# A change to a kernel

A Trainium2 kernel in raw Bass. Each change is traced through the code before it is run; then its result is given, and at the end why.

## The inputs

From the reference program:

~~~python
D_MODEL = 1024
BATCH = 1
SEQ = 256
DEPTH = 2
GRID_W = 64
CTX_LEN = 256
EPS = 1e-6
GLA_HEADS = 4
GLA_DV = D_MODEL // 2 // GLA_HEADS
GLA_DK = GLA_DV // 2
GLA_RANK = 16
GLA_NORMALIZER = 16.0
GLA_CHUNK = 64
CONV_CH = D_MODEL // 2
CONV_WIDTH = 31
ATT_HEAD_DIM = 128
ATT_HEADS = D_MODEL // ATT_HEAD_DIM
ATT_KV_HEADS = max(1, ATT_HEADS // 4)
ATT_BLOCK = 128
ROPE_THETA = 10000.0
MOE_GROUPS = 4
MOE_EXPERTS_PER_GROUP = 4
MOE_EXPERTS = MOE_GROUPS * MOE_EXPERTS_PER_GROUP
MOE_TOP_K = 2
MOE_HIDDEN = D_MODEL // 2
N_EVEN = (DEPTH + 1) // 2
N_ODD = DEPTH // 2
EVEN_SPLITS = [GLA_HEADS * GLA_DK, GLA_HEADS * GLA_DK, GLA_HEADS * GLA_DV, GLA_HEADS * GLA_DV,
               GLA_RANK, GLA_RANK, CONV_CH, CONV_CH]
EVEN_IN = int(sum(EVEN_SPLITS))
EVEN_MIX = GLA_HEADS * GLA_DV + CONV_CH
ODD_IN = (ATT_HEADS + 2 * ATT_KV_HEADS) * ATT_HEAD_DIM
ODD_MIX = ATT_HEADS * ATT_HEAD_DIM
kernel_name = "hybrid_gla_conv_gqa_hmoe_dit"
~~~

The reference program's inputs, by name, type and shape:

~~~text
x: float32 [1, 256, 1024]
c: float32 [1, 1024]
ctx: float32 [1, 256, 1024]
c_ctx: float32 [1024]
ada_w: float32 [2, 1024, 6144]
ada_b: float32 [2, 6144]
even_w_in: float32 [1, 1024, 2592]
even_dec_w_f: float32 [1, 16, 256]
even_dec_b_f: float32 [1, 256]
even_dec_w_b: float32 [1, 16, 256]
even_dec_b_b: float32 [1, 256]
even_gla_norm_g: float32 [1, 128]
even_conv_w: float32 [1, 31, 1, 512]
even_conv_b: float32 [1, 512]
even_conv_norm_g: float32 [1, 512]
even_conv_norm_b: float32 [1, 512]
even_w_out: float32 [1, 1024, 1024]
odd_w_in: float32 [1, 1024, 1536]
odd_q_norm_g: float32 [1, 128]
odd_k_norm_g: float32 [1, 128]
odd_w_out: float32 [1, 1024, 1024]
moe_w_group: float32 [2, 1024, 4]
moe_b_group: float32 [2, 4]
moe_w_router: float32 [2, 1024, 4, 4]
moe_b_router: float32 [2, 4, 4]
moe_w_gate: float32 [2, 16, 1024, 512]
moe_w_up: float32 [2, 16, 1024, 512]
moe_w_down: float32 [2, 16, 512, 1024]
final_norm_g: float32 [1024]
~~~

## The kernel

This version passes the check below. Parts that the changes do not touch are left out, as marked.

~~~python
from contextlib import ExitStack
import numpy as np
import concourse.bass as bass
from concourse import mybir
ALU = mybir.AluOpType
ACT = mybir.ActivationFunctionType
F32 = mybir.dt.float32
I32 = mybir.dt.int32
U32 = mybir.dt.uint32
AX_X = mybir.AxisListType.X
P = 128
D = 1024
KC = D // P
NT = 4
NLAT = 2
# ... lines 16 to 24 left out
NEXP, EPG = 16, 4
HID = 512
HC = HID // P
CAP = (96, 64)
MAXOV = 10
assert max((2 * n * P - 2) // cap for n, cap in zip((NT, NLAT), CAP)) == MAXOV
NTL = NEXP + MAXOV + 1
NE = (NEXP + 1, NEXP)
EPS = 1e-6
NO_TOKEN = 2 * NT * P
# ... lines 35 to 38 left out
C_EPS, C_W4, C_E, C_OVI, C_TOK, C_SEL = 896, 897, 901, 917, 933, 937
# ... lines 40 to 42 left out
C_END = C_SUM + NEXP + EPG
A_Q, A_K, A_V, A_R, A_U, A_MIX = 0, 1024, 2048, 4096, 6144, 6144 + NPT * 2 * SEG
A_END = A_MIX + 4096
M_H2, M_XG, M_XT, M_HID, M_HT, M_Y, M_SM = 0, 2048, 4096, 6144, 7168, 8192, 10240
# ... lines 47 to 109 left out
    after = range(len(freed), len(freed) + 3)
    return [slot[b] for b in freed] + [k % SLOTS for k in after], [nth[b] for b in freed]
def hybrid_dit(nc, A, out):
# ... lines 113 to 116 left out
    with ctx:
# ... lines 118 to 120 left out
        def sem(name):
            if name not in sems:
                sems[name] = ctx.enter_context(nc.semaphore(name))
            return sems[name]
# ... lines 125 to 130 left out
        cst = sb("cst", [P, C_END])
# ... lines 132 to 137 left out
        ps = ctx.enter_context(nc.psum_tensor("ps", [P, 8, 512], F32))
# ... lines 139 to 144 left out
        def view(o, *dims):
            n = int(np.prod(dims))
            v = ar[:, o:o + n]
            if len(dims) == 2:
                v = v.rearrange("p (a b) -> p a b", a=dims[0])
            if len(dims) == 3:
                v = v.rearrange("p (a b c) -> p a b c", a=dims[0], b=dims[1])
            return v
# ... lines 153 to 175 left out
        h2s, xg, xgT = view(M_H2, 2, D), view(M_XG, 2, D), view(M_XT, 2, KC, P)
        hid, hidT, yb = view(M_HID, 2, HID), view(M_HT, 2, HC, P), view(M_Y, 2, D)
        yg = [hflat[:, 0:2048].rearrange("p (k n) -> p k n", k=2), modrow, view(M_XT, 2, D), view(M_HID, 2, D)]
        last_mix = view(M_H2, 3, 512)
        q_tok, kv_tok = view(O_Q, 2, D), view(O_KV, NT, 512)
        qhT, khT = view(O_QT, HEADS, 256), view(O_KT, KV, 512)
        prob, probT = view(O_P, 2, 512), view(O_PT, 2, NT, 256)
        ohT = view(O_O, HEADS, 256)
        rt = view(O_PT, 4, 512)
# ... lines 185 to 192 left out
        R = {k: small(NT * n) for k, n in dict(
            gm=1, ge=4, gx=4, gs=1, pg=1, eq=4, sc=4, mx=1, ohg=4, el=4, m1=1, oh1=4, e2=4, m2=1,
            oh2=4, dd=1, ex=1, dn=1, rd=1, M12=32, MM=20, t12=32, lower=32,
# ... lines 196 to 198 left out
        tile_hot = small(2 * NT * NTL)
        slot_hot = view(M_Y, 2 * NT, P)
        last_hot = small(NT * CAP[0]).rearrange("p (j n) -> p j n", j=NT)
        last_w, not_now = small(2 * NT), small(2 * NT)
        logitsT = view(M_Y + 2 * NT * P, 512)
        w1, w2 = sm[:, 0:4], sm[:, 4:8]
        key_rows, key_diag = view(M_H2, 8, P), view(M_H2 + 8 * P, 8, P)
        half = 2 * NLAT * NTL
        assert half + NTL + 9 <= 2 * NT * NTL
        slot_col, key_cols = tile_hot[:, half:half + NTL], tile_hot[:, half + NTL:half + NTL + 8]
# ... lines 209 to 215 stand in the diff
        idx = sm[:, 24:24 + NTL].bitcast(I32)
        idxc = sm[:, 24 + NTL:26 + NTL].bitcast(I32)
        ov_n = sm[0:1, 53:54].bitcast(I32)
        ov_e = sm[0:1, 54:54 + MAXOV].bitcast(I32)
        assert 26 + NTL <= 53 and 54 + MAXOV <= 64
# ... lines 221 to 247 left out
                eng.wait_ge(sem("block_used"), at["ein", 0, kind] + 1)
# ... lines 249 to 254 left out
                eng.wait_ge(sem("block_used"), at["oin", 0, {"kv": 2, "q0": 0, "q1": 1}[OUNITS[u][0]]] + 1)
# ... lines 256 to 261 left out
                eng.wait_ge(sem("block_used"), at["eout" if l == 0 else "oout", 0, h] + 1)
            else:
                eng.wait_ge(sem("res_ps"), (0 if l == 0 else 2 * (NT - 1)) + (n - 1) * h + j + 1)
        def wait_expert(eng, kind, l, e):
            if isinstance(e, int):
# ... lines 267 to 270 left out
                eng.wait_ge(sem("block_used"), at[kind, l, e] + 1)
            else:
                eng.wait_ge(sem("block_used"), 3 * e + (at[kind, l, 2] - 5))
# ... lines 274 to 276 left out
        def xgt_copy(l, p, k):
            n = CAP[l]
# ... lines 279 to 283 left out
        IDX_BANK = (0, 3)
# ... lines 285 to 291 left out
        def store_y(tile, p, done):
            to = y_rows.rearrange("(t s) n -> t s n", s=CAP[0])[tile, :, :]
            nc.scalar.dma_start(to[:, 0:768], yb[0:CAP[0], p, 0:768]).then_inc(done, 16)
            nc.scalar.dma_start(to[:, 768:D].rearrange("(g q) n -> q g n", g=3),
                                yb[CAP[0]:P, p, 0:768].rearrange("q (g n) -> q g n", g=3)).then_inc(done, 16)
# ... lines 297 to 303 stand in the diff
            return (2 * (s // 3) + r) if l == 0 else s // 3
        MOD_AT = {(0, 0): (0, 4, 0), (0, 1): (KC * 4, 8, 2), (1, 0): (KC * 12, 12, 0), (1, 1): (KC * 12, 12, 6)}
        def mod(l, w, scale, c, r):
# ... lines 307 to 315 left out
        def xn_of(k):
            return view(O_O, 2, D) if k == 2 else xn
        def turn_bank(l, j):
            return 4 + 2 * (j % 2) if l == 0 else 4
        NORM = {(0, 0): (0, NT), (0, 1): (1, NT), (1, 0): (2, NT), (1, 1): (3, NLAT)}
        MS = {0: 1, 1: 2, 2: 2 + NT, 3: 5 + 2 * NT}
        MS_HEADS = 2 + 2 * NT
        MS_END = 5 + 2 * NT + NLAT
        SQBASE = {0: 0, 1: NT, 2: 2 * NT, 3: 3 * NT}
        NBASE = {1: 0, 2: NT, 3: 2 * NT}
        @block.sync
        def _(sp):
# ... lines 328 to 353 left out
                    sp.wait_ge(sem("block_used"), k - SLOTS + 1)
# ... lines 355 to 357 left out
            sp.dma_start(cst[:, :], A["consts"]).then_inc(sem("consts_in"), 16)
# ... lines 359 to 367 left out
                        sp.wait_ge(sem("block_used"), i0 + k - SLOTS + 1 + SLOTS * t)
# ... lines 369 to 387 left out
                            sp.wait_ge(sem("block_used"), i0 + k - SLOTS + 1)
# ... lines 389 to 403 left out
            sp.wait_ge(sem("out_stored"), 16 * NLAT)
        @block.tensor
        def _(pe):
            def mm(o, l, r, start=True, stop=True):
                return nc.tensor.matmul(o, l, r, start=start, stop=stop)
# ... lines 409 to 421 left out
                m.then_inc(sem("block_used"), 1)
            def ada_turn(g, bank):
                pe.wait_ge(sem("ada_added"), 2 * g + 2)
                w = 2 * ADA_GROUPS[g][2]
                for c in range(KC):
                    dims = modrow_of(g)[:, c * P:(c + 1) * P] if g == 0 else modrow_of(g)[:, c::KC]
                    m = mm(ps[:, bank, w * c:w * c + w], dims, cst[:, C_SEL:C_SEL + w])
                m.then_inc(sem("mod_cols"), 1)
            def gate_broadcast(l, s):
                col = C_SEL + 2 * (s - ADA_GROUPS[l + 1][1])
                for r in ((0, 1) if l == 0 else (0,)):
# ... lines 433 to 439 stand in the diff
                pe.wait_ge(sem("silu_ready"), 1)
                pe.wait_ge(sem("consts_in"), 16)
# ... lines 442 to 455 left out
            def odd_rows_turned(j):
                q = NBASE[2] + j
                pe.wait_ge(sem("xn_ready"), q + 1)
                for h in range(2):
                    pe.wait_ge(sem("hT_act" if h == 0 else "hT_dve"), q)
                    for cc in range(4):
                        m = nc.tensor.transpose(ps[:, 2 + h, cc * P:(cc + 1) * P], xn_of(2)[:, j % 2, 4 * h + cc::KC], ident)
                    m.then_inc(sem("xnT"), 1)
            def rows_turned(l, j):
                k = NORM[l, 1][0]
                q = NBASE[k] + j
                pe.wait_ge(sem("xn_ready"), q + 1)
                if l == 0 and j == 0:
                    pe.wait_ge(sem("gate_taken"), 8)
                for h in range(2):
                    if l == 1 and j >= 1:
                        pe.wait_ge(sem("hT_act" if h == 0 else "hT_dve"), q)
                    elif j >= 2:
                        pe.wait_ge(sem("hT_act" if h == 0 else "hT_dve"), q - 1)
# ... lines 475 to 478 left out
            def logits(l, j):
                q = NBASE[NORM[l, 1][0]] + j
                pe.wait_ge(sem("hT_act"), q + 1)
                pe.wait_ge(sem("hT_dve"), q + 1)
# ... lines 483 to 506 left out
            def gate_lines():
                pe.wait_ge(sem("z_ready"), 2)
                pe.wait_ge(sem("par_taken"), 1)
                for j in range(NT):
                    mm(ps[:, 4 + j, :], z_all[:, j * P:(j + 1) * P], dec_w).then_inc(sem("gate_lin"), 1)
# ... lines 512 to 544 left out
                m.then_inc(sem("block_used" if n == 3 else "proj"), 1)
# ... lines 546 to 664 left out
            def out_proj(l, blocks, operand, n_tiles, base):
                for h in range(2):
                    i = blocks[h]
                    arrived(pe, i)
                    for j in range(n_tiles):
                        u = n_tiles * h + j
                        if u >= 4:
                            pe.wait_ge(sem("res_taken"), base + u - 3)
                        for c in range(KC):
                            m = mm(ps[:, u % 4, :], operand(c, j), blk(i)[:, c, :], c == 0, c == KC - 1)
                        m.then_inc(sem("block_used" if j == n_tiles - 1 else "res_ps"), 1)
                        if h == 1:
                            beside_out(l, j)
            def even_out():
                pe.wait_ge(sem("conv_ready"), NPT)
                pe.wait_ge(sem("gate_taken"), 4)
                i = at["eout", 0, 0]
                arrived(pe, i)
                for c in (4, 5, 6, 7, 0, 1, 2, 3):
                    if c == 0:
                        gate_broadcast(0, 5)
# ... lines 686 to 691 left out
                            m.then_inc(sem("block_used" if j == NT - 1 else "res_ps"), 1)
# ... lines 693 to 696 left out
                for j in range(NT):
                    pe.wait_ge(sem("res_taken"), j + 1)
                    for c in range(KC):
                        m = mm(ps[:, j, :], mix[:, c, j * P:(j + 1) * P], blk(i)[:, c, :], c == 0, c == KC - 1)
                    m.then_inc(sem("block_used" if j == NT - 1 else "res_ps"), 1)
                    beside_out(0, j)
            def rows_and_router(l):
                n = NORM[l, 1][1]
# ... lines 705 to 715 stand in the diff
                    for j in tiles:
                        m = mm(ps[:, 1, 32 * j:32 * j + 20], logitsT[:, j * P:(j + 1) * P], cst[:, C_SUM:C_SUM + 20])
                    return m
                def residual_placed(j):
                    for h in range(2):
                        nc.tensor.matmul(acc(j, h), ident, x[:, j, h * 512:(h + 1) * 512], start=True, stop=False,
                                         skip_group_check=True)
# ... lines 723 to 737 stand in the diff
                M = R["MM"]
                end = 256 + 16 * (n + 1)
                for d in range(n + 1):
# ... lines 741 to 758 stand in the diff
                    bank, o = (3 + c // 4, (c % 4) * n) if l == 0 else (2, c * n)
                    m = nc.tensor.transpose(ps[:, bank, o:o + n], xg[0:n, p, c * P:(c + 1) * P], ident[0:n, 0:n])
                return m
            def do_product(l, p, up, w):
                bank = 1 if up else 0
                for c in range(KC):
                    if l == 0:
                        for g in range(3):
                            m = mm(ps[32 * g:32 * g + 32, bank, 0:3 * P], xgT[:, p, c, 32 * g:32 * g + 32],
# ... lines 768 to 774 left out
                    for g in range(2):
                        m = mm(ps[64 * g:64 * g + 64, bank, 0:256], xgT[:, p, c, 0:64],
# ... lines 777 to 786 left out
            def do_down(l, p, w):
                if l == 0:
                    def tokens(g, c):
                        return hidT[:, p, c, 32 * g:32 * g + 32] if c < 3 else hidT[:, p, g, 96:128]
                    for c in range(HC):
                        for g in range(3):
                            mm(ps[32 * g:32 * g + 32, 5, :], tokens(g, c), w[:, c, 0:512], c == 0, c == HC - 1)
# ... lines 794 to 797 left out
                    for c in range(HC):
                        for g in range(3):
                            mm(ps[32 * g:32 * g + 32, 6, 0:256], tokens(g, c), w[:, c, 512:768], c == 0, c == HC - 1)
                        m = mm(ps[96:128, 6, 0:256], tokens(2, c), w[:, c, 768:D], c == 0, c == HC - 1)
                    return m
                for c in range(HC):
                    for h in range(2):
                        m = mm(ps[64 * h:64 * h + 64, Y_BANK, :], hidT[:, p, c % 2, 64 * (c // 2):64 * (c // 2) + 64],
# ... lines 806 to 812 stand in the diff
                               j == 0, j == NLAT - 1)
                m.then_inc(sem("xgT_ps"), 1)
            def xt(l, e, p):
                pe.wait_ge(sem(f"xg_in{p}"), 16 * (XGB[l][p] + 1 - l * (1 - p)) + 8 * (e - p))
                if not (isinstance(e, int) and e == 0 and l == 0):
                    pe.wait_ge(sem("xgT_act"), EB[l] + e)
                    pe.wait_ge(sem("xgT_dve"), e if l == 0 else EB[1])
                if l == 1:
                    if not (isinstance(e, int) and e < 2):
# ... lines 822 to 824 left out
            def gate_up(l, e, p, i, t, up):
# ... lines 826 to 830 left out
                if not (isinstance(e, int) and e == 0 and l == 0):
                    pe.wait_ge(sem("hid_ready" if up else "silu_done"), EB[l] + e)
                do_product(l, p, up, blk(i)).then_inc(sem("block_used"), 1)
            def hidden_t(l, e, p):
                pe.wait_ge(sem("hid_ready"), EB[l] + e + 1)
                if not (isinstance(e, int) and e == 0 and l == 0):
                    pe.wait_ge(sem("hidT_ready"), EB[l] + e)
                do_hidden_t(l, p).then_inc(sem("hidT_ps"), 1)
            def down(l, e, p, i, t):
                pe.wait_ge(sem(f"block_in{SLOT[i]}"), 16 * NTH[i] + 16 * t)
                pe.wait_ge(sem("hidT_ready"), EB[l] + e + 1)
                if not (isinstance(e, int) and e == 0):
# ... lines 843 to 846 left out
                do_down(l, p, wd).then_inc(sem("block_used"), 1)
# ... lines 848 to 856 left out
            def key_spread():
                pe.wait_ge(sem("mix_src"), 2)
                pe.wait_ge(sem("hid_ready"), EB[1] + 1)
                mm(ps[:, 1, :], ones, key_diag[:, 0:4, :].rearrange("p a b -> p (a b)"))
                mm(ps[:, 3, :], ones, key_diag[:, 4:8, :].rearrange("p a b -> p (a b)")).then_inc(sem("mix_src_ps"), 1)
            def last_turned():
                pe.wait_ge(sem("mix_src"), 1)
                for j in range(NT):
                    nc.tensor.transpose(ps[0:96, 7, j * P:(j + 1) * P], last_hot[:, j, 0:96], ident)
                    for g, b in enumerate((7, 5, 6)):
                        m = mm(ps[96:P, b, j * P:(j + 1) * P], last_hot[:, j, 32 * g:32 * g + 32], ident)
                m.then_inc(sem("mix_src_ps"), 1)
            def mix_rows(j):
# ... lines 870 to 875 left out
                mm(ps[:, b, :], last_mix[0:96, 0, cols], yb[0:96, 0, 0:512])
                mm(ps[:, b + 1, 0:256], last_mix[0:96, 0, cols], yb[0:96, 0, 512:768])
                for g in range(3):
                    m = mm(ps[:, b + 1, 256:512], last_mix[96:P, g, cols], yb[96:P, 0, 256 * g:256 * g + 256], g == 0, g == 2)
                m.then_inc(sem("mixed"), 1)
            def experts(l):
# ... lines 882 to 888 stand in the diff
                    last_turned()
                else:
                    key_spread()
                def step(e, p, i, t, last=False):
                    gate_up(l, e, p, i, t, False)
                    if isinstance(e, int) and e == 1:
# ... lines 895 to 955 left out
            def odd_mixer():
# ... lines 957 to 959 left out
                for u, (kind, j) in enumerate(OUNITS):
                    if kind == "kv":
                        pe.wait_ge(sem("hT_act"), NBASE[2] + j + 1)
                        pe.wait_ge(sem("hT_dve"), NBASE[2] + j + 1)
# ... lines 964 to 970 left out
                    m.then_inc(sem("block_used" if oproj_last(u) else "oproj"), 1)
# ... lines 972 to 992 left out
                def score(u):
# ... lines 994 to 996 left out
                    mm(ps[:, u % 3, :], qhT[:, h, j * P:(j + 1) * P], khT[:, h // 4, :]).then_inc(sem("score_ps"), 1)
# ... lines 998 to 1033 left out
        def _(act):
            chain = [0]
            def link(ins):
                chain[0] += 1
                ins.then_inc(sem("act_chain"), 1)
                act.wait_ge(sem("act_chain"), chain[0])
            A_ = nc.scalar.activation
            def gates(l, sections=(2, 5)):
                for s in sections:
                    for r in ((0, 1) if l == 0 else (0,)):
                        for h in range(2):
                            act.wait_ge(sem("gate_rows"), gate_unit(l, s, r, h) + 1)
                            to, bank = gb[:, gate_slot(l, s, r), h * 512:(h + 1) * 512], GATE_BANK[l, s][h]
                            if (l, s) == (1, 5):
                                A_(gb[64 * h:64 * h + 64, 1, 0:512], ps[64 * h:64 * h + 64, bank, :], ACT.Copy)\
                                    .then_inc(sem("gate_taken"), 1)
                            else:
                                A_(to, ps[:, bank, :], ACT.Copy).then_inc(sem("gate_taken"), 1)
            def mod_taken(g, bank):
                act.wait_ge(sem("mod_cols"), g + 1)
                o, w = MOD_AT[ADA_GROUPS[g][0], (0, 1, 0)[g]][:2]
                A_(modT[:, o:o + KC * w], ps[:, bank, 0:KC * w], ACT.Copy).then_inc(sem("mod_taken"), 1)
# ... lines 1056 to 1076 left out
            def modulated(l, w, j, bank):
                q = NBASE[NORM[l, w][0]] + j
                act.wait_ge(sem("xnT"), 2 * q + 1)
                for cc in range(4):
                    r = 0 if j < NLAT else 1
                    ins = A_(hT[:, cc, j * P:(j + 1) * P], ps[:, bank, cc * P:(cc + 1) * P], ACT.Identity,
                             bias=mod(l, w, 0, cc, r), scale=mod(l, w, 1, cc, r))
                ins.then_inc(sem("hT_act"), 1)
            def row_root(k, j):
                act.wait_ge(sem("sq_done"), SQBASE[k] + j)
                if j >= 2:
                    act.wait_ge(sem("xnT"), 2 * (NBASE[k] + j - 1))
# ... lines 1089 to 1091 left out
            def tail_norm(l):
                k, n = NORM[l, 1]
                for j in range(n):
                    act.wait_ge(sem("x_added"), (2 * NT if l else 0) + n + j + 1)
# ... lines 1096 to 1110 stand in the diff
                       .then_inc(sem(f"h2_stored{j % 2}"), 16)
            def router(l):
                act.wait_ge(sem("g_shift"), l + 1)
                A_(R["gx"][:, 0:4 * NORM[l, 1][1]], R["ge"][:, 0:4 * NORM[l, 1][1]], ACT.Exp).then_inc(sem("g_exp"), 1)
                act.wait_ge(sem("e_shift"), l + 1)
                A_(R["ex"][:, 0:NORM[l, 1][1]], R["dd"][:, 0:NORM[l, 1][1]], ACT.Exp).then_inc(sem("e_exp"), 1)
            def xgt_half(l, e, p):
                act.wait_ge(sem("xgT_ps"), EB[l] + e + 1)
                wait_expert(act, "u", l, e - 2)
                A_(*xgt_copy(l, p, 0), ACT.Copy).then_inc(sem("xgT_act"), 1)
            def silu(l, e, p):
                wait_expert(act, "g", l, e)
                if not (isinstance(e, int) and e < 2 and l == 0):
                    act.wait_ge(sem("hidT_ps"), EB[l] + e - 1)
                A_(hid[:, p, 0:hid_width(l)], ps[:, 0, 0:hid_width(l)], ACT.Silu).then_inc(sem("silu_done"), 1)
            def y_half(e, p):
                wait_expert(act, "d", 0, e)
                y_free(act, e, p)
                A_(*y_copy(p, 0), ACT.Copy).then_inc(sem("y_act"), 1)
                if isinstance(e, int) and e == LAST:
# ... lines 1131 to 1134 left out
            def last_taken():
# ... lines 1136 to 1138 left out
                A_(last_mix[0:96, 0, :], ps[0:96, 7, :], ACT.Copy).then_inc(sem("mix_src_taken"), 1)
                for g, b in enumerate((7, 5, 6)):
                    A_(last_mix[96:P, g, :], ps[96:P, b, :], ACT.Copy).then_inc(sem("mix_src_taken"), 1)
# ... lines 1142 to 1210 left out
            def decays(pt):
                for d in range(2):
# ... lines 1213 to 1215 left out
                    A_(lastS[:, 2 * pt + d, :], end, ACT.Copy).then_inc(sem("last_ready"), 1)
# ... lines 1217 to 1230 left out
            def outputs_taken(pt):
                for hh in range(2):
                    h = 2 * pt + hh
                    act.wait_ge(sem("o_sum"), h + 1)
                    A_(mix[:, h, :], ps[:, O_BANK[pt][hh], :], ACT.Copy).then_inc(sem("o_copied"), 1)
# ... lines 1236 to 1248 left out
            def even_mixer():
# ... lines 1250 to 1288 left out
                act.wait_ge(sem("gate_taken"), 8)
            def odd_mixer():
# ... lines 1291 to 1299 left out
                for u, (kind, j) in enumerate(OUNITS):
                    wait_oproj(act, u)
                    dst = kv_tok[:, j, :] if kind == "kv" else q_tok[:, j, (0 if kind == "q0" else 512):][:, 0:512]
                    A_(dst, ps[:, u % 2, :], ACT.Copy).then_inc(sem("oproj_taken"), 1)
# ... lines 1304 to 1321 left out
                for kv in range(KV):
                    act.wait_ge(sem("qkT_ps"), kv + 1)
                    A_(khT[:, kv, :], ps[:, 4 + kv, :], ACT.Copy).then_inc(sem("qkT_taken"), 1)
                for h4 in range(2):
                    for j in range(NLAT):
                        act.wait_ge(sem("qkT_ps"), KV + 2 * h4 + j + 1)
                        A_(qhT[:, 4 * h4:4 * h4 + 4, j * P:(j + 1) * P],
                           ps[:, 6 + j, :].rearrange("p (a b) -> p a b", a=4), ACT.Copy).then_inc(sem("qkT_taken"), 1)
# ... lines 1330 to 1344 left out
            def prob_t(v):
# ... lines 1346 to 1349 left out
                A_(probT[:, h % 2, :, j * P:(j + 1) * P], ps[:, 3 + v % 2, :].rearrange("p (c n) -> p c n", c=NT), ACT.Copy)\
                    .then_inc(sem("probT_taken"), 1)
            def head_out(h):
                act.wait_ge(sem("oh_ps"), h + 1)
                A_(ohT[:, h, :], ps[:, 5 + h % 2, 0:256], ACT.Copy).then_inc(sem("oh_taken"), 1)
            for j in range(NT):
                src = A["x"] if j < NLAT else A["ctx"]
                act.dma_start(x[:, j, :], src[0, (j % 2) * P:(j % 2 + 1) * P, :]).then_inc(sem(f"x_in{j}"), 16)
            act.wait_ge(sem("c_in"), 32)
            act.wait_ge(sem("silu_zero"), 1)
            A_(silu_c[:, :, 10:12], c_cols[:, :, :].rearrange("p r c -> p c r"), ACT.Silu).then_inc(sem("silu_ready"), 1)
# ... lines 1361 to 1373 stand in the diff
            for j in range(NLAT):
                act.wait_ge(sem("sq_done"), SQBASE[3] + NLAT + j)
                A_(hflat[:, j * D:(j + 1) * D], ps[:, 4 + 2 * j:6 + 2 * j, :].rearrange("p a b -> p (a b)"), ACT.Square,
# ... lines 1377 to 1379 left out
            for j in range(NLAT):
# ... lines 1381 to 1383 left out
        def _(dve):
            chain = [0]
            def link(ins):
                chain[0] += 1
                ins.then_inc(sem("dve_chain"), 1)
                dve.wait_ge(sem("dve_chain"), chain[0])
            V = nc.vector
            def ada_added(g):
# ... lines 1392 to 1394 left out
                for h in range(2):
                    dve.wait_ge(sem("block_used"), ada_last(g, h) + 1)
                    row = modrow_of(g)[:, h * 512:(h + 1) * 512]
                    V.scalar_tensor_tensor(row, ps[:, ADA_BANK[g] + h, :], cst[:, C_ADD + g:C_ADD + g + 1], row,
# ... lines 1399 to 1420 left out
            def modulated(l, w, j, bank):
# ... lines 1422 to 1427 left out
                ins.then_inc(sem("hT_dve"), 1)
# ... lines 1429 to 1462 left out
            def row_norm(k, j):
# ... lines 1464 to 1468 left out
                if k == 2 and j >= 2:
                    dve.wait_ge(sem("xnT"), 2 * (NBASE[k] + j) - 2)
                V.tensor_scalar(xn_of(k)[:, j % 2, :], x[:, j, :], rstd[:, j:j + 1], None, ALU.mult)\
                    .then_inc(sem("xn_ready"), 1)
            def router(l):
                n = NORM[l, 1][1]
# ... lines 1475 to 1479 left out
                def r16(name):
                    return R[name][:, 0:16 * n].rearrange("p (j k) -> p j k", k=16)
                def b4(name):
                    return R[name][:, 0:n].unsqueeze(2).to_broadcast([P, n, 4])
                def first_one(dst, name):
                    w4 = cst[:, C_W4:C_W4 + 4].unsqueeze(1).to_broadcast([P, n, 4])
                    link(V.tensor_tensor(r4("sc"), r4(name), w4, ALU.mult))
                    link(V.tensor_reduce(r("mx"), r4("sc"), AX_X, ALU.max))
                    link(V.tensor_tensor(r4(dst), r4("sc"), b4("mx"), ALU.is_equal))
# ... lines 1489 to 1492 left out
                link(V.memset(R["MM"][:, 16 * n:16 * n + 16], 0.0))
                dve.wait_ge(sem("logits_ps"), first + n)
                V.tensor_copy(logitsT[:, (n - 1) * P:n * P], ps[:, 0, (n - 1) * P:n * P]).then_inc(sem("logitsT"), 1)
                dve.wait_ge(sem("logits"), l + 1)
# ... lines 1497 to 1504 stand in the diff
                first_one("ohg", "eq")
                t16 = r16("tmp").rearrange("p j (g e) -> p j g e", g=4)
                link(V.tensor_tensor(t16, lgv[:, :, 4:20].rearrange("p j (g e) -> p j g e", g=4),
                                     r4("ohg").unsqueeze(3).to_broadcast([P, n, 4, 4]), ALU.mult))
                link(V.tensor_reduce(r4("el"), t16.rearrange("p j g e -> p j e g"), AX_X, ALU.add))
                link(V.tensor_reduce(r("m1"), r4("el"), AX_X, ALU.max))
                link(V.tensor_tensor(r4("eq"), r4("el"), b4("m1"), ALU.is_equal))
# ... lines 1512 to 1515 left out
                link(V.tensor_tensor(r4("eq"), r4("e2"), b4("m2"), ALU.is_equal))
# ... lines 1517 to 1522 left out
                def over_experts(ap):
                    return ap.unsqueeze(1).unsqueeze(1).to_broadcast([P, 2, n, 16])
                for k, o in enumerate(("oh1", "oh2")):
                    link(V.tensor_tensor(r32("M12")[:, k].rearrange("p j (g e) -> p j g e", g=4),
                                         r4("ohg").unsqueeze(3).to_broadcast([P, n, 4, 4]),
                                         r4(o).unsqueeze(2).to_broadcast([P, n, 4, 4]), ALU.mult))
                V.tensor_tensor(r16("MM"), r32("M12")[:, 0], r32("M12")[:, 1], ALU.add).then_inc(sem("chosen"), 1)
                experts_row = over_experts(cst[:, C_E:C_E + 16])
                link(V.tensor_tensor(r32("t12"), r32("M12"), experts_row, ALU.mult))
                link(V.tensor_reduce(r12("ek"), r32("t12"), AX_X, ALU.add))
                V.tensor_scalar(r12("ne"), r12("ek"), -1.0, float(NEXP - 1), ALU.mult, ALU.add)
                link(V.tensor_tensor(r32("lower"), experts_row, r12("ek").unsqueeze(3).to_broadcast([P, 2, n, 16]), ALU.is_lt))
                dve.wait_ge(sem("ranks"), l + 1)
                cap = CAP[l]
                thr = cst[:, C_THR + MAXOV * l:C_THR + MAXOV * (l + 1)].unsqueeze(1)
# ... lines 1538 to 1553 stand in the diff
                V.tensor_reduce(r12("xk"), r32("t12"), AX_X, ALU.add)
                link(V.tensor_reduce(R["kk"][:, 0:2 * n], ct, AX_X, ALU.add))
                V.scalar_tensor_tensor(r12("sl"), r12("kk"), -float(cap), r12("r12"), ALU.mult, ALU.add)
# ... lines 1557 to 1560 left out
                th = tile_hot[:, 0:2 * n * NTL].rearrange("p (t k) -> p t k", t=2 * n)
                th4 = tile_hot[:, 0:2 * n * NTL].rearrange("p (k j t) -> p k j t", k=2, t=NTL)
                V.tensor_tensor(slot_hot[:, 0:2 * n, :], ps[:, 1, 384:512].unsqueeze(1).to_broadcast([P, 2 * n, P]),
                                R["sl"][:, 0:2 * n].unsqueeze(2).to_broadcast([P, 2 * n, P]), ALU.is_equal)
                if l == 1:
                    V.tensor_scalar(slot_col, ps[:, 1, 384:384 + NTL], 64.0, float(NO_TOKEN), ALU.mult, ALU.add)
                link(V.tensor_tensor(th, ps[:, 1, 384:384 + NTL].unsqueeze(1).to_broadcast([P, 2 * n, NTL]),
                                     R["tile"][:, 0:2 * n].unsqueeze(2).to_broadcast([P, 2 * n, NTL]), ALU.is_equal))
                V.tensor_tensor(th4, th4, cst[:, C_TOK:C_TOK + n].unsqueeze(1).unsqueeze(3).to_broadcast([P, 2, n, NTL]),
                                ALU.mult).then_inc(sem("slots_ready"), 1)
                py = r12("py") if l == 0 else key_cols[:, 0:4].rearrange("p (k j) -> p k j", k=2)
                link(V.scalar_tensor_tensor(py, r12("tile"), float(cap), r12("sl"), ALU.mult, ALU.add))
                if l == 1:
# ... lines 1574 to 1581 stand in the diff
                    return R[name][:, 0:n]
                dve.wait_ge(sem("g_exp"), l + 1)
                link(V.tensor_reduce(r("gs"), R["gx"][:, 0:4 * n].rearrange("p (j k) -> p j k", k=4), AX_X, ALU.add))
                link(V.reciprocal(r("pg"), r("gs")))
                dve.wait_ge(sem("e_exp"), l + 1)
                link(V.tensor_scalar(r("dn"), r("ex"), 1.0, None, ALU.add))
                link(V.reciprocal(r("rd"), r("dn")))
                link(V.tensor_tensor(w1[:, 0:n], r("pg"), r("rd"), ALU.mult))
                link(V.tensor_tensor(w2[:, 0:n], w1[:, 0:n], r("ex"), ALU.mult))
                if l == 0:
# ... lines 1592 to 1594 left out
                    V.tensor_scalar(last_w, R["tile"], float(LAST), None, ALU.is_equal)
                    link(V.tensor_scalar(not_now, R["tile"], float(EARLY), None, ALU.is_ge))
                    link(V.scalar_tensor_tensor(posy_early, not_now, 4096.0, R["py"], ALU.mult, ALU.add))
                    link(V.scalar_tensor_tensor(not_now, R["tile"], float(EARLY), last_w, ALU.is_lt, ALU.add))
# ... lines 1599 to 1603 left out
                    hot = slot_hot[:, :, 0:CAP[0]]
                    link(V.tensor_tensor(hot, hot, last_w.unsqueeze(2).to_broadcast([P, 2 * NT, CAP[0]]), ALU.mult))
                    V.tensor_tensor(last_hot, slot_hot[:, 0:NT, 0:CAP[0]], slot_hot[:, NT:2 * NT, 0:CAP[0]], ALU.add)\
# ... lines 1607 to 1621 left out
                if l == 1:
                    link(V.tensor_copy(key_cols[:, 4:8].rearrange("p (k j) -> p k j", k=2),
                                       sm[:, 0:8].rearrange("p (k j) -> p k j", k=2)[:, :, 0:n]))
                    for b in range(2):
                        dve.wait_ge(sem(f"h2_stored{b}"), 8 * (NT + NLAT))
                    V.tensor_tensor(key_diag, ident.unsqueeze(1).to_broadcast([P, 8, P]),
                                    key_cols.unsqueeze(2).to_broadcast([P, 8, P]), ALU.mult).then_inc(sem("mix_src"), 1)
# ... lines 1629 to 1728 left out
            def residual(l, n_tiles, base):
                for h in range(2):
                    for j in range(n_tiles):
# ... lines 1732 to 1734 left out
                        if l == 0 and u == 0:
                            dve.wait_ge(sem("gate_taken"), 4)
                        V.tensor_tensor(res[:, u % 2, :], ps[:, u % 4, :], gb[:, slot, h * 512:(h + 1) * 512], ALU.mult)\
                            .then_inc(sem("res_taken"), 1)
                        dve.wait_ge(sem("res_taken"), base + u + 1)
                        V.tensor_tensor(x[:, j, h * 512:(h + 1) * 512], x[:, j, h * 512:(h + 1) * 512], res[:, u % 2, :],
                                        ALU.add).then_inc(sem("x_added"), 1)
                        if h == 1:
                            tail_norm(l, j)
                dve.wait_ge(sem("x_added"), base + 2 * n_tiles)
# ... lines 1745 to 1926 left out
            for j in range(NLAT):
                dve.wait_ge(sem("sq_done"), SQBASE[3] + NLAT + j + 1)
# ... lines 1929 to 1935 left out
        def _(pool):
            chain = [0]
            def link(ins):
                chain[0] += 1
                ins.then_inc(sem("pool_chain"), 1)
                pool.wait_ge(sem("pool_chain"), chain[0])
            G = nc.gpsimd
            def ada_bias(g):
# ... lines 1944 to 1946 left out
                link(G.memset(modrow_of(g), 0.0))
                if g == 2:
                    for t in range(EARLY, NEXP + MAXOV):
                        pool.dma_start(y_rows[t * CAP[0]:(t + 1) * CAP[0], :], modrow[0:CAP[0], 0, :])\
# ... lines 1951 to 1955 left out
            def router_params(l):
                wv = w_rt.rearrange("p (c k) -> p c k", k=32)
                link(G.memset(w_rt, 0.0))
# ... lines 1959 to 1962 left out
                pool.dma_start(r_bias[:, 0:4], A["moe_b_group"][l:l + 1, :].to_broadcast([P, 4])).then_inc(sem("router_in"), 16)
                pool.dma_start(r_bias[:, 4:20], A["moe_b_router"][l:l + 1].rearrange("a g e -> a (g e)").to_broadcast([P, 16]))\
                    .then_inc(sem("router_in"), 16)
# ... lines 1966 to 1975 stand in the diff
                G.tensor_copy(idxc[:, p:p + 1], idx[:, e:e + 1] if isinstance(e, int) else idx[:, ex])\
                    .then_inc(sem("idx_col"), 1)
                pool.wait_ge(sem("idx_col"), EB[l] + e + 1 - l)
                pool.sem_inc(sem("waits_passed"), 1)
                G.indirect_dma_start(xg[0:CAP[l], p, :], None, h2_rows,
                                     bass.IndirectOffsetOnAxis(ap=idxc[0:CAP[l], p:p + 1], axis=0),
                                     bounds_check=NT * P - 1, oob_is_err=False)\
                    .then_inc(sem(f"xg_in{p}"), 16)
            def overflow(l):
                first = 1 - l
                n = pool.value_load(ov_n, min_val=0, max_val=MAXOV)
                with pool.If(n > first):
# ... lines 1988 to 1994 left out
                    with pool.Fori(first, n) as k:
                        t = k - first
                        G.tensor_copy(idxc[:, b:b + 1], idx[:, bass.ds(k + NEXP, 1)]).then_inc(sem(f"ov_col{l}"), 1)
                        pool.wait_ge(sem(f"ov_col{l}"), t + 1)
                        pool.sem_inc(sem("waits_passed"), 1)
                        G.indirect_dma_start(xg[0:CAP[l], b, :], None, h2_rows,
                                             bass.IndirectOffsetOnAxis(ap=idxc[0:CAP[l], b:b + 1], axis=0),
# ... lines 2002 to 2005 left out
            def y_cleared(j):
                link(G.memset(yg[j].rearrange("p k n -> p (k n)"), 0.0))
            def y_gather(j, rows):
# ... lines 2009 to 2026 left out
                        pool.wait_ge(sem("block_used"), at["u" if j == 2 else "d", 0, LAST] + 1)
# ... lines 2028 to 2031 left out
            link(G.memset(par_rows, 0.0))
            link(G.memset(dec_w, 0.0))
            link(G.memset(z_all[32:33, :], 1.0))
            pool.sem_inc(sem("z_ready"), 1)
            G.memset(u_in[:, :, :, :].rearrange("p a b c -> p (a b c)"), 0.0).then_inc(sem("u_zero"), 1)
# ... lines 2037 to 2048 left out
            def gathers(l):
                if l == 0:
# ... lines 2051 to 2056 stand in the diff
                with pool.Fori(0, NEXP // 2 - 1) as t:
                    gather(l, 2 * t + 2, 0)
                    gather(l, 2 * t + 3, 1)
# ... lines 2060 to 2066 left out
            for dst, src in ((gb[:, 2, :], A["final_norm_g"].rearrange("(a n) -> a n", a=1).to_broadcast([P, D])),
                             (gb[:, 3, 0:P], A["odd_q_norm_g"].to_broadcast([P, P])),
                             (gb[:, 3, P:2 * P], A["odd_k_norm_g"].to_broadcast([P, P]))):
# ... lines 2070 to 2092 left out
~~~

## The check

Each version is built for the chip and then run in the instruction-level simulator with its race detector on. The run must end, and the outputs must be finite and agree with the reference within bounds. A version can fail by a data race, a semaphore race, a deadlock, NaN or inf, wrong values, a read of memory that it has not written, or a refusal by the build. The simulator fills memory that was never written with NaN and refuses most reads of bytes that still belong to an earlier tile.

## Change 1, to the kernel above

~~~diff
--- before.py
+++ after.py
@@ -209,7 +209,8 @@
         slot_of = tile_hot[:, half + NTL + 8:half + NTL + 9]
         mixw = hid[:, :, 256:512]
         pick = hidT[:, 0, 2, :].rearrange("p (j n) -> p j n", j=NLAT)
-        count_row, place = hidT[:, 0, 3, 0:CAP[1]], hidT[:, 1, 3, 0:NLAT]
+        count_row, place = hidT[:, 0, 3, 0:CAP[0]], hidT[:, 1, 3, 0:2 * NT]
+        first_hot = view(M_HID, 2, NT * CAP[0])
         key_hit = yb[:, :, 512:1024]
         posy, posy_early = sm[:, 16:24].bitcast(I32), sm[:, 8:16].bitcast(I32)
         EARLY = NEXP - 2
@@ -297,7 +298,9 @@
         def y_free(eng, e, p):
             if not (isinstance(e, int) and e < 2):
                 eng.wait_ge(sem(f"y_stored{p}"), 16 * e - 16 * p)
-        GATE_BANK = {(0, 2): (0, 2), (0, 5): (5, 7), (1, 2): (6, 7), (1, 5): (6, 7)}
+        GATE_BANK = {(0, 2): (0, 2), (0, 5): (5, 7), (1, 2): (5, 6), (1, 5): (7, 1)}
+        FIRST_IDX_BANK = (0, 4)
+        H2_BANK = ((2, 4, 2, 6), (2, 2))
         def gate_unit(l, s, r, h):
             return (4 * (s // 3) + 2 * r + h) if l == 0 else 8 + 2 * (s // 3) + h
         def gate_slot(l, s, r):
@@ -433,7 +436,7 @@
                     for h in range(2):
                         k = gate_unit(l, s, r, h)
                         if k >= 2:
-                            pe.wait_ge(sem("gate_taken"), k - 1)
+                            pe.wait_ge(sem("gate_taken"), k - 1 if l == 0 else 8)
                         mm(ps[:, GATE_BANK[l, s][h], :], cst[:, col + r:col + r + 1].to_broadcast([P, P]),
                            modrow_of(l + 1)[:, h * 512:(h + 1) * 512]).then_inc(sem("gate_rows"), 1)
             def first_norm():
@@ -705,11 +708,12 @@
                 def rows(tiles):
                     for j in tiles:
                         q = (NT if l else 0) + j
-                        if q:
-                            pe.wait_ge(sem("h2_act"), q)
+                        if j:
+                            pe.wait_ge(sem("h2_act"), q - 1 + l)
                         for h in range(2):
+                            pe.wait_ge(sem("hT_act" if h == 0 else "hT_dve"), NBASE[NORM[l, 1][0]] + j + 1)
                             for cc in range(4):
-                                m = nc.tensor.transpose(ps[:, 2 + h, cc * P:(cc + 1) * P],
+                                m = nc.tensor.transpose(ps[:, H2_BANK[l][j] + h, cc * P:(cc + 1) * P],
                                                         hT[:, 4 * h + cc, j * P:(j + 1) * P], ident)
                         m.then_inc(sem("h2_ps"), 1)
                 def expert_sums(tiles):
@@ -723,15 +727,18 @@
                 if l == 1:
                     pe.wait_ge(sem("x_added"), 2 * NT + 2 * NLAT)
                     residual_placed(1)
+                rows([0])
                 rows_turned(l, n - 1)
                 logits(l, n - 2)
+                if l == 0:
+                    rows([1])
                 pe.wait_ge(sem("logitsT"), 2 * l + 1)
                 expert_sums(range(n - 1))
                 logits(l, n - 1)
                 mm(ps[:, 1, 384:512], ones, cst[:, C_TRI:C_TRI + P])
                 pe.wait_ge(sem("logitsT"), 2 * l + 2)
                 expert_sums([n - 1]).then_inc(sem("logits"), 1)
-                rows(range(min(n, 2)))
+                rows(range(2 - l, n))
                 if l == 1:
                     residual_placed(0)
                 pe.wait_ge(sem("chosen"), l + 1)
@@ -741,18 +748,25 @@
                     m = nc.tensor.matmul(ps[:, 1, 256 + 16 * d:end], cst[:, C_TRI:C_TRI + P] if d == 0 else ones,
                                          M[:, 0:16 * (n + 1 - d)], start=d == 0, stop=d == n, skip_group_check=True)
                 m.then_inc(sem("ranks"), 1)
-                rows(range(2, n))
                 if l == 1:
                     pe.wait_ge(sem("h2_act"), NT + NLAT)
                     first_picked()
+                else:
+                    for e in range(2):
+                        pe.wait_ge(sem("picked"), e + 1)
+                        for j in range(NT):
+                            m = mm(ps[0:CAP[0], FIRST_IDX_BANK[e], 0:1], first_hot[:, e, j * CAP[0]:(j + 1) * CAP[0]],
+                                   cst[:, C_TOK + j:C_TOK + j + 1], j == 0, j == NT - 1)
+                        m.then_inc(sem("idx_ps"), 1)
+                    gate_broadcast(1, 2)
                 pe.wait_ge(sem("slots_ready"), l + 1)
                 for k in range(2 * n):
                     m = mm(ps[:, IDX_BANK[l], 0:NTL], slot_hot[:, k, :], tile_hot[:, k * NTL:(k + 1) * NTL],
                            k == 0, k == 2 * n - 1)
                 m.then_inc(sem("idx_ps"), 1)
                 if l == 0:
-                    gate_broadcast(1, 2)
                     gate_broadcast(1, 5)
+                    pe.wait_ge(sem("idx_ready"), 2)
             def do_xt(l, p):
                 n = CAP[l]
                 for c in range(KC):
@@ -806,7 +820,7 @@
                                w[:, c, h * 512:(h + 1) * 512], c == 0, c == HC - 1)
                 return m
             def first_picked():
-                pe.wait_ge(sem("picked"), 1)
+                pe.wait_ge(sem("picked"), 3)
                 for c in range(KC):
                     for j in range(NLAT):
                         m = mm(ps[:, 2, CAP[1] * c:CAP[1] * (c + 1)], h2s[:, j, c * P:(c + 1) * P], pick[:, j, :],
@@ -882,7 +896,10 @@
                 pe.wait_ge(sem("h2_act"), NT + NLAT if l else NT)
                 if l == 0:
                     xt(l, 0, 0)
+                    pe.wait_ge(sem("idx_ready"), 3)
                 gate_up(l, 0, 0, at["g", l, 0], 0, False)
+                if l == 0:
+                    pe.wait_ge(sem("gate_taken"), 12)
                 gate_up(l, 0, 0, at["u", l, 0], 0, True)
                 xt(l, 1, 1)
                 if l == 0:
@@ -1096,15 +1113,16 @@
                     row_root(k, j)
                     if j:
                         modulated(l, 1, j - 1, turn_bank(l, j - 1))
+                rows(l, [0])
                 modulated(l, 1, n - 1, turn_bank(l, n - 1))
-            def rows(l):
-                k, n = NORM[l, 1]
-                for j in range(n):
+                rows(l, range(1, n))
+            def rows(l, tiles):
+                for j in tiles:
                     q = NT * l + j
                     act.wait_ge(sem("h2_ps"), q + 1)
                     if j >= 2:
                         act.wait_ge(sem(f"h2_stored{j % 2}"), 16 * (j // 2))
-                    A_(h2s[:, j % 2, :], ps[:, 2:4, :].rearrange("p a b -> p (a b)"), ACT.Copy)\
+                    A_(h2s[:, j % 2, :], ps[:, H2_BANK[l][j]:H2_BANK[l][j] + 2, :].rearrange("p a b -> p (a b)"), ACT.Copy)\
                         .then_inc(sem("h2_act"), 1)
                     act.wait_ge(sem("h2_act"), q + 1)
                     act.dma_start(h2_rows[j * P:(j + 1) * P, :], h2s[:, j % 2, :])\
@@ -1361,13 +1379,11 @@
             first_norm()
             even_mixer()
             tail_norm(0)
-            rows(0)
             router(0)
             gates(1)
             experts(0)
             odd_mixer()
             tail_norm(1)
-            rows(1)
             router(1)
             experts(1)
             act.wait_ge(sem("summed"), 1)
@@ -1497,8 +1513,7 @@
                 dve.wait_ge(sem("router_in"), 64 * (l + 1))
                 link(V.tensor_tensor(lgv, ps[:, 1, 0:32 * n].rearrange("p (j k) -> p j k", k=32)[:, :, 0:20],
                                      r_bias.unsqueeze(1).to_broadcast([P, n, 20]), ALU.add))
-                if l == 1:
-                    V.tensor_scalar(count_row, ps[:, 1, 384:384 + CAP[1]], 1.0, None, ALU.add)
+                V.tensor_scalar(count_row[:, 0:CAP[l]], ps[:, 1, 384:384 + CAP[l]], 1.0, None, ALU.add)
                 link(V.tensor_reduce(r("gm"), lgv[:, :, 0:4], AX_X, ALU.max))
                 V.tensor_tensor(r4("ge"), lgv[:, :, 0:4], b4("gm"), ALU.subtract).then_inc(sem("g_shift"), 1)
                 link(V.tensor_tensor(r4("eq"), lgv[:, :, 0:4], b4("gm"), ALU.is_equal))
@@ -1538,16 +1553,25 @@
                 cc = cmp_c.rearrange("p (e k) -> p e k", e=NEXP)
                 ct = cmp_t[:, 0:2 * n * MAXOV].rearrange("p (t k) -> p t k", t=2 * n)
                 ranks = ps[:, 1, 256:256 + 16 * n].rearrange("p (j e) -> p j e", e=16)
-                if l == 1:
-                    link(V.scalar_tensor_tensor(place, ranks[:, :, 0], 1.0, r16("MM")[:, :, 0], ALU.add, ALU.mult))
-                    V.tensor_tensor(pick, count_row.unsqueeze(1).to_broadcast([P, NLAT, CAP[1]]),
-                                    place.unsqueeze(2).to_broadcast([P, NLAT, CAP[1]]), ALU.is_equal).then_inc(sem("picked"), 1)
+                place_of = place[:, 0:2 * n].rearrange("p (e j) -> p e j", e=2)
+                link(V.scalar_tensor_tensor(place_of.rearrange("p e j -> p j e"), ranks[:, :, 0:2], 1.0, r16("MM")[:, :, 0:2],
+                                            ALU.add, ALU.mult))
+                for e in range(2 - l):
+                    hot = pick if l == 1 else first_hot[:, e, :].rearrange("p (j n) -> p j n", j=NT)
+                    V.tensor_tensor(hot, count_row[:, 0:cap].unsqueeze(1).to_broadcast([P, n, cap]),
+                                    place_of[:, e, :].unsqueeze(2).to_broadcast([P, n, cap]), ALU.is_equal)\
+                        .then_inc(sem("picked"), 1)
                 ranks = ranks.unsqueeze(1).to_broadcast([P, 2, n, 16])
                 V.tensor_tensor(r32("t12"), r32("M12"), ranks, ALU.mult)
                 link(V.tensor_tensor(cc, ps[:, 1, 256 + 16 * n:272 + 16 * n].unsqueeze(2).to_broadcast([P, NEXP, MAXOV]),
                                      thr.to_broadcast([P, NEXP, MAXOV]), ALU.is_gt))
                 V.tensor_reduce(r12("r12"), r32("t12"), AX_X, ALU.add)
                 link(V.tensor_reduce(nov, cc, AX_X, ALU.add))
+                if l == 0:
+                    for e in range(2):
+                        dve.wait_ge(sem("idx_ps"), e + 1)
+                        V.tensor_scalar(idx[0:cap, e:e + 1], ps[0:cap, FIRST_IDX_BANK[e], 0:1], float(NO_TOKEN), None, ALU.add)\
+                            .then_inc(sem("idx_ready"), 1)
                 V.tensor_tensor(r32("t12"), r32("lower"), over_experts(nov), ALU.mult)
                 link(V.tensor_tensor(ct, R["r12"][:, 0:2 * n].unsqueeze(2).to_broadcast([P, 2 * n, MAXOV]),
                                      thr.to_broadcast([P, 2 * n, MAXOV]), ALU.is_ge))
@@ -1574,8 +1598,10 @@
                     link(V.scalar_tensor_tensor(slot_of, cst[:, C_LO + P - 1:C_LO + P], -64.0, cst[:, C_TOK:C_TOK + 1],
                                                 ALU.mult, ALU.add))
                     link(V.tensor_scalar(slot_col, slot_col, slot_of, None, ALU.add))
-                dve.wait_ge(sem("idx_ps"), l + 1)
-                V.tensor_scalar(idx, ps[:, IDX_BANK[l], 0:NTL], float(NO_TOKEN), None, ALU.add).then_inc(sem("idx_ready"), 1)
+                dve.wait_ge(sem("idx_ps"), l + 3)
+                o = 2 - 2 * l
+                V.tensor_scalar(idx[:, o:NTL], ps[:, IDX_BANK[l], o:NTL], float(NO_TOKEN), None, ALU.add)\
+                    .then_inc(sem("idx_ready"), 1)
             def weights_and_overflow(l):
                 n = NORM[l, 1][1]
                 def r(name):
@@ -1966,10 +1992,12 @@
             def dispatch(l):
                 pool.wait_ge(sem("chosen"), l + 1)
                 link(G.memset(xg[:, :, :].rearrange("p a b -> p (a b)"), 0.0))
-                pool.wait_ge(sem("idx_ready"), l + 1)
+                pool.wait_ge(sem("idx_ready"), 1 + 3 * l)
                 for p in range(2):
                     pool.wait_ge(sem(f"h2_stored{p}"), 8 * (NT if l == 0 else NT + NLAT))
             def gather(l, e, p):
+                if l == 0 and isinstance(e, int) and e == 1:
+                    pool.wait_ge(sem("idx_ready"), 2)
                 if not (isinstance(e, int) and e < 2 and l == 0):
                     pool.wait_ge(sem("xgT_ps"), EB[l] + e - 1)
                 ex = e if isinstance(e, int) else bass.ds(e, 1)
@@ -2051,6 +2079,7 @@
                     gather(l, 0, 0)
                 gather(l, 1, 1)
                 if l == 0:
+                    pool.wait_ge(sem("idx_ready"), 3)
                     pool.wait_ge(sem("gate_taken"), 12)
                     for j in range(2):
                         y_cleared(j)
~~~

### Trace

Step 1. Hunks in order.
- 209: `count_row` grows to 96 columns, `place` to 8, and `first_hot` is 768 columns at M_HID.
- 297: `GATE_BANK` for l=1 becomes (5,6) and (7,1). `FIRST_IDX_BANK` is (0,4). `H2_BANK` is (2,4,2,6) and (2,2).
- 433: the l=1 gate wait becomes the constant 8.
- 705/723/741: h2 transposes are split up and moved earlier. Two first-expert index products and `gate_broadcast(1, 2)` come before `slots_ready`.
- 806, 882: `picked` counts to 3, with new `idx_ready` and `gate_taken` waits.
- 1096, 1361: ACT `rows` moves inside `tail_norm`.
- 1497–1574: DVE builds `first_hot`, writes idx columns 0 and 1 early, and the rest later.
- 1966, 2051: Pool waits on `idx_ready` 1, 2, 3, and 4 for l=1.

Step 2. Semaphore totals. `picked`: two increments at l=0 and one at l=1, so 3 is right. `idx_ps`: 2+1 at l=0, then 1. DVE waits 1, 2, then `l + 3` = 3 and 4. `idx_ready`: 3 at l=0, 4 at l=1; Pool's `1 + 3 * l` gives 1 and 4. `h2_stored` still reaches 48 per parity, matching `8 * (NT + NLAT)`. All agree.

Step 3. H2 banks at l=0, tile by tile. `turn_bank(0,j)` gives 4,6,4,6.
Tile 0 goes to banks 2,3 before `rows_turned(0,3)`. Those banks last held out-projection units 6 and 7, read by DVE's `residual`. The waits seen are `hT_act`/`hT_dve` ≥ 1 plus those inside `beside_out` and DVE `tail_norm`, which are left out. Whether unit 7's read of bank 3 is ordered depends on whether `row_norm(1,2)` comes after it, so this stays open.
Tile 1 goes to banks 4,5 after `logits(0,2)`, which waits `hT_act`, `hT_dve` ≥ 3, so turned rows 2 have been read. Closed.
Tile 2 goes to banks 2,3, with wait `h2_act` ≥ q-1 = 1: tile 0 is copied. Closed.
Tile 3 goes to banks 6,7, with waits hT ≥ 4 and `h2_act` ≥ 2: turned rows 3 have been read. Closed.

Step 4. l=1: rows([0]) comes after `x_added` ≥ 12, so banks 2,3 are free of the residual. Tile 1 waits `h2_act` ≥ 5-1+1 = 5, which is tile 0 of this layer. Closed.

Step 5. Deadlock question: does ACT's earlier `rows(l, [0])` wait on something PE issues only after ACT? At l=0 PE's rows([0]) needs only `hT_act` and `hT_dve` ≥ 1, of which ACT gives the first in the loop at j=1, and PE issues it ahead of `rows_turned(l, n-1)`. ACT's tiles 2 and 3 need h2_ps 3 and 4, which PE issues after `logits`, and those depend on DVE's `logitsT` and, of ACT's work, only on what ACT issues ahead of its waits for them. DVE reaches `weights_and_overflow` (the wait on `g_exp`) after `router`. No cycle in the printed lines.

Step 6. First index products. Bank 0 held logits, copied by DVE before `chosen`, and PE has waited `chosen`. Bank 4 held tile 1, and PE waited `h2_act` ≥ 2 before tile 3. DVE reads both columns before `slots_ready`, and the full idx product into bank 0 waits `slots_ready`. Closed.

Step 7. `gate_broadcast(1, 2)` now writes banks 5 and 6. Units are k=8 and 9. The only wait is `pe.wait_ge(sem("gate_taken"), k - 1 if l == 0 else 8)`, already met since `rows_turned(0,0)` waited 8. The last reader of bank 5 is ACT's copy of tile 1, covered by `h2_act` ≥ 2.
The last reader of bank 6 is ACT's copy of tile 3: `ps[:, H2_BANK[l][j]:H2_BANK[l][j] + 2, :]` with j=3, banks 6 and 7. That copy completes at `h2_act` = 4.
Which PE wait between the tile 3 transposes and this matmul requires `h2_act` ≥ 4? In order: `chosen` (DVE), `picked` 1 and 2 (DVE), `gate_taken` ≥ 8 (already passed). DVE's path to `picked` waits `logits_ps`, `logits`, `router_in` and `ranks` in the printed lines, none from ACT's rows. Lines 1512–1515 and 1517–1522 are left out, in the router's arithmetic.
ACT before that copy also waits on `h2_stored0` ≥ 16 and `h2_stored1` ≥ 16, DMA completions, so it can lag freely. The old order had rows in banks 2,3 and gates in 6,7, so this pair is new.
The PE write of bank 6 and the ACT read of bank 6 are thus unordered. The Trainium skill's PSUM page says two engines on one bank and quadrant at once collide, even at different addresses, and that PSUM is to be semaphore-guarded by bank × quadrant.

Step 8. `gate_broadcast(1, 5)` writes banks 7 and 1. PE waited `slots_ready`, so DVE's reads of bank 1 (`ps[:, 1, 384:512]`) are done. Bank 7 also belongs to tile 3's copy, and `slots_ready` comes from DVE, so the same gap exists. `h2_act` ≥ NT is waited for only in `experts(0)`, afterwards.

Step 9. Experts: xt(0,0) writes banks 3,4; `h2_act` ≥ 4 and `idx_ready` ≥ 2 stand before it. The gate product in bank 0 waits `idx_ready` 3, and the up product in bank 1 waits `gate_taken` 12. Closed.

Step 10. Index columns. DVE writes `idx[0:cap, e:e+1]`, 96 partitions, for columns 0 and 1, and later `idx[:, 2:NTL]`. Pool's `G.tensor_copy(idxc[:, p:p + 1], idx[:, e:e + 1] ...)` reads all 128 partitions. Partitions 96–127 of columns 0 and 1 have no printed writer at l=0; whether `sm` is cleared lies in left-out lines. The gather uses only `idxc[0:CAP[l]]`, so values are unaffected, but an unwritten read is a second candidate. It occurs later than Step 7's matmul or near it.

Step 11. Operand legality: the index writes go to SBUF from PSUM with one PSUM input each. `first_hot` at 768 of 1024 columns fits M_HID. `count_row` ends at column 96 of 128. Closed.

Step 12. Weighing: the bank 6 and 7 overlap between ACT's tile 3 copy and the l=1 gate products rests on printed waits and holds on every schedule as an unordered pair. The partial idx write is weaker, as it depends on an unseen clear. The bank 3 question is undecided. The forecast is a data race on PSUM bank 6.

Verdict before the run: it fails with a data race (chance of passing: 12 in 100).

### Result

The version failed with a data race.

~~~text
PsumBankConflict: PSUM bank conflict (core 0): PE WRITE(ps) and the earlier DVE READ(ps) both use PSUM bank 3, partitions 0-31, and nothing orders them: the earlier instruction is DVE instruction #268 and engine PE is only synchronized with DVE instructions through #267.
Prior Instruction I-4964 : DVE TensorTensor wait:S[block_used]>=31 out=[dt.float32@ar_set+6656:[[12528, 128], [1, 512]]] in=[dt.float32@ps_set+1536:[[4096, 128], [1, 512]], dt.float32@gb_set+1536:[[4096, 128], [1, 512]]] op=AluOpType.mult  update:S[res_taken]++1
Current Instruction I-1272 :  PE Matmult wait:S[hT_dve]>=1 out=[dt.float32@ps_set+1536:[[4096, 128], [1, 128]]] in=[dt.float32@cst_set:[[992, 128], [1, 128]], dt.float32@hT_set+2048:[[4096, 128], [1, 128]]] start_tensor_calc=True stop_tensor_calc=True is_transpose=True tile_size=(128, 128) tile_position=(0, 0) 
~~~

## Trying a fix

Step 3 left this pair open; the message settles it. DVE instruction #268 is the product of `residual` that waits `block_used` ≥ 31, reads bank 3 (`ps_set+1536`) and writes `ar_set+6656`: unit 7, `u % 4` = 3. The PE transpose is the h=1 half of tile 0, put there by the new early `rows([0])` and `H2_BANK[0][0]` = 2. Its `hT_dve` ≥ 1 synchronizes PE with DVE only through #267. Layer 0 has 2 * NT = 8 products, so PE needs `res_taken` ≥ 8 there; that covers unit 6 in bank 2 too and keeps the early position. The same slip stands at `gate_broadcast(1, 2)`: banks 6 and 7 still belong to ACT's tile 3 copy (Steps 7 and 8), so `h2_act` ≥ NT must precede it.

~~~diff
--- before.py
+++ after.py
@@ -728,4 +728,6 @@
                     pe.wait_ge(sem("x_added"), 2 * NT + 2 * NLAT)
                     residual_placed(1)
+                if l == 0:
+                    pe.wait_ge(sem("res_taken"), 2 * NT)
                 rows([0])
                 rows_turned(l, n - 1)
@@ -759,4 +761,5 @@
                                    cst[:, C_TOK + j:C_TOK + j + 1], j == 0, j == NT - 1)
                         m.then_inc(sem("idx_ps"), 1)
+                    pe.wait_ge(sem("h2_act"), NT)
                     gate_broadcast(1, 2)
                 pe.wait_ge(sem("slots_ready"), l + 1)
~~~

Unit 7's product is ordered before bank 3 is rewritten, and all four h2 copies before banks 6 and 7 are. Neither wait should deadlock: `rows_turned(0, 3)` likely needs the DVE work behind unit 7 anyway, and ACT's last copy needs only transposes already issued and stores. The upper partitions of `idx` probably hold old mixer bytes, if `sm` lies at M_SM. Left-out scratch in the regions of `h2s`, `count_row` and `first_hot` remains the main risk. Chance of passing: 73 in 100.

The patched version read memory that it had not written, or went out of bounds.

~~~text
RuntimeError: Attempt to read data for sbuf tensor sm (id: 18) accessed memory that's partially uninitialized
~~~

### A second try, on top of the first

The bank 3 conflict is no longer reported; a second fault that it hid now shows, the candidate of Step 10. The message names `sm`, partially uninitialized. So `sm` is a tensor of its own, and the first forecast's guess of old mixer bytes was wrong. At l=0 the new lines write `idx[0:cap, e:e + 1]`, 96 partitions, for columns 0 and 1, and the later write begins at column `o` = 2. `gather` still copies `idx[:, e:e + 1]`, 128 partitions, so it reads 32 never written. The indirect DMA uses only `idxc[0:CAP[l], p:p + 1]`. The repair here keeps the copy to those partitions. Widening the early write would read bank rows that the first-expert products do not produce. The overflow copy reads columns from NEXP on, written in full, and can stand.

~~~diff
--- before.py
+++ after.py
@@ -2005,5 +2005,5 @@
                     pool.wait_ge(sem("xgT_ps"), EB[l] + e - 1)
                 ex = e if isinstance(e, int) else bass.ds(e, 1)
-                G.tensor_copy(idxc[:, p:p + 1], idx[:, e:e + 1] if isinstance(e, int) else idx[:, ex])\
+                G.tensor_copy(idxc[0:CAP[l], p:p + 1], idx[0:CAP[l], e:e + 1] if isinstance(e, int) else idx[0:CAP[l], ex])\
                     .then_inc(sem("idx_col"), 1)
                 pool.wait_ge(sem("idx_col"), EB[l] + e + 1 - l)
~~~

The copy then reads only partitions 0 to 95 at l=0 and 0 to 63 at l=1, all written by DVE before the `idx_ready` counts that Pool waits for, and exactly what the gather consumes. Counts and waits do not change. The dynamic column slice keeps its form with a shorter partition range. What remains is a later fault in layer 0's experts or in layer 1, where the moved rows and banks touch left-out lines. Chance of passing: 80 in 100.

The patched version passed the check.

The pass confirms the three edits together; it was not run on a chip. The `res_taken` wait and the narrower copy answer the two reported faults. The `h2_act` wait was not tested alone, and no run reported the pair it orders. The patch cures the faults, keeps the early `rows([0])` and gives up only the freedom to start before those waits. The forecasts' "likely needs the DVE work" and "if `sm` lies at M_SM" were guesses at left-out lines; the second was wrong. The first try also says that `hT_dve` ≥ 1 orders PE after DVE through #267. The message gives #267 as the last DVE instruction that PE is synchronized with, and does not say which of PE's waits reaches it.

## Why change 1 failed

In the kernel before the change, `rows` followed `rows_turned(l, n - 1)`, which waits `xn_ready` ≥ 4. Tile 3's norm likely follows both of its adds, and so the last residual product; that order protected bank 3.

The rule is on the Trainium skill's PSUM page, which measures a TensorE write against a VectorE read of one bank and quadrant as `PSUM_COLLISION`, often with wrong data. On a chip the two accesses could collide too, if they overlap in time.

The second fault has its own rule: a copy may read only bytes that an instruction ordered before it has written, whether its producer or an earlier clear.

The trace in hindsight. The race was forecast on the wrong pair: step 12 says "The forecast is a data race on PSUM bank 6", while the message names bank 3. Step 3 found that pair, then left it open because `beside_out` and DVE `tail_norm` are not printed; the result settles it as unordered.

Steps 7 and 8 (banks 6 and 7 against ACT's tile 3 copy) stand on the printed waits, but no run reported that pair; the patched version adds `pe.wait_ge(sem("h2_act"), NT)` there. Step 10's unwritten partitions 96–127 are real: the first try's run stopped on a partially uninitialized read of `sm`. The patched version copies only `0:CAP[l]`.

To carry over. When a PE write is moved earlier in its queue, find the last reader of each bank it targets, and check that a wait still issued before it covers that reader's final unit, not just the tile being written. When a write is narrowed, check every copy that reads it: narrow the copy, or see that something else writes the rest first.
